# A change to a kernel

A Trainium2 kernel in raw Bass. Each change is traced through the code before it is run; then its result is given, and at the end why.

## The inputs

From the reference program:

~~~python
D_MODEL = 1024
BATCH = 1
SEQ = 128
DEPTH = 1
DEC_BATCH = 1
DEC_SEQ = 1024
PAST_LEN = 128
GRID_W = 64
MIX_WIDTH = D_MODEL
MLSTM_WIDTH = MIX_WIDTH // 2
FOURIER_WIDTH = MIX_WIDTH - MLSTM_WIDTH
MLSTM_HEADS = 4
HEAD_DIM = MLSTM_WIDTH // MLSTM_HEADS
FOURIER_GROUPS = 4
FOURIER_GROUP_DIM = FOURIER_WIDTH // FOURIER_GROUPS
CHUNK = 128
N_GATES = 4 * MLSTM_HEADS
OFF_Q = 0
OFF_K = MLSTM_WIDTH
OFF_V = 2 * MLSTM_WIDTH
OFF_O = 3 * MLSTM_WIDTH
OFF_G = 4 * MLSTM_WIDTH
OFF_F = OFF_G + N_GATES
IN_COLS = OFF_F + FOURIER_WIDTH
N_EXPERTS = 16
CAPACITY_FACTOR = 2
D_EXPERT = 2 * D_MODEL
N_MOD = 6
EPS = 1e-6
kernel_name = "hymba_mlstm_fnet_ec_moe_diffusion_step"
_drawn_inputs = setup_inputs
def setup_inputs(seed: int = 0) -> dict:
    key = jax.random.key(seed)
    ks = jax.random.split(key, 20)
    D, H, dh, E, F = D_MODEL, MLSTM_HEADS, HEAD_DIM, N_EXPERTS, D_EXPERT
    nrm = jax.random.normal
    b_in = 0.02 * nrm(ks[9], (DEPTH, IN_COLS), jnp.float32)
    fbias = jnp.linspace(3.0, 6.0, H, dtype=jnp.float32)
    b_in = b_in.at[:, OFF_G + H:OFF_G + 2 * H].add(fbias)
    b_in = b_in.at[:, OFF_G + 3 * H:OFF_G + 4 * H].add(fbias)
    return {
        "x_prompt": nrm(ks[0], (BATCH, SEQ, D), jnp.float32),
        "x_sample": nrm(ks[1], (DEC_BATCH, DEC_SEQ, D), jnp.float32),
        "state_C": 0.3 * nrm(ks[2], (DEC_BATCH, DEPTH, 2, H, dh, dh), jnp.float32),
        "state_n": 0.3 * nrm(ks[3], (DEC_BATCH, DEPTH, 2, H, dh), jnp.float32),
        "state_m": nrm(ks[4], (DEC_BATCH, DEPTH, 2, H), jnp.float32),
        "c": nrm(ks[5], (DEC_BATCH, D), jnp.float32),
        "c_ctx": nrm(ks[6], (D,), jnp.float32),
        "ada_w": 0.5 * D ** -0.5 * nrm(ks[7], (DEPTH, D, N_MOD * D), jnp.float32),
        "ada_b": 0.02 * nrm(ks[8], (DEPTH, N_MOD * D), jnp.float32),
        "norm1_g": 1.0 + 0.05 * nrm(ks[10], (DEPTH, D), jnp.float32),
        "norm2_g": 1.0 + 0.05 * nrm(ks[11], (DEPTH, D), jnp.float32),
        "w_in": D ** -0.5 * nrm(ks[12], (DEPTH, D, IN_COLS), jnp.float32),
        "b_in": b_in,
        "head_g": 1.0 + 0.05 * nrm(ks[13], (DEPTH, H, dh), jnp.float32),
        "w_out": MIX_WIDTH ** -0.5 * nrm(ks[14], (DEPTH, MIX_WIDTH, D), jnp.float32),
        "router_w": D ** -0.5 * nrm(ks[15], (DEPTH, D, E), jnp.float32),
        "exp_w1": D ** -0.5 * nrm(ks[16], (DEPTH, E, D, F), jnp.float32),
        "exp_w3": D ** -0.5 * nrm(ks[17], (DEPTH, E, D, F), jnp.float32),
        "exp_w2": F ** -0.5 * nrm(ks[18], (DEPTH, E, F, D), jnp.float32),
        "final_g": 1.0 + 0.05 * nrm(ks[19], (D,), jnp.float32),
    }
def setup_inputs(seed=0):
    import zlib
    import numpy as np
    out = dict(_drawn_inputs(seed))
    spreads = {}
    factors = {'state_C': 4.074, 'state_n': 8.0, 'state_m': 4.565, 'norm2_g': 5.025, 'head_g': 8.0}
    for name, (base, spread) in spreads.items():
        noise = np.random.default_rng([zlib.crc32(name.encode()), seed]).standard_normal(out[name].shape)
        drawn = base * np.exp(spread * noise) if base else spread * noise
        out[name] = __import__('jax').numpy.asarray(drawn.astype(out[name].dtype))
    for name, factor in factors.items():
        out[name] = (out[name] * factor).astype(out[name].dtype)
    return out
~~~

## The kernel

This version passes the check below. Parts that the changes do not touch are left out, as marked.

~~~python
from contextlib import ExitStack, contextmanager
import concourse.bass as bass
from concourse import mybir
from concourse.alu_op_type import AluOpType as ALU
ACT = mybir.ActivationFunctionType
AX = mybir.AxisListType
F32 = mybir.dt.float32
U32 = mybir.dt.uint32
P = 128
D = 1024
DT = D // P
PROMPT, LATENT = 128, 1024
ROWS = PROMPT + LATENT
TILES = ROWS // P
GRID_W = 64
GRID_H = LATENT // GRID_W
HEADS = 4
WIDTH = 512
HD = WIDTH // HEADS
# ... lines 20 to 24 left out
E = 16
# ... lines 26 to 43 left out
    def did(self, instruction, sem=None):
        sem = sem or self.own
        instruction.then_inc(sem, 1)
        self.count[sem.name] = self.count.get(sem.name, 0) + 1
        self.added[sem.name] = self.added.get(sem.name, 0) + 1
        self.latest = sem
    def settle(self):
        self.engine.wait_ge(self.latest, self.count[self.latest.name])
# ... lines 52 to 60 left out
def modulation(nc, g):
    NB, RING = MOD_COLS // 512, 3
    ctx = ExitStack()
    with ctx:
# ... lines 65 to 89 left out
        with nc.Block() as block:
# ... lines 91 to 116 left out
            def _(pe):
                pe.wait_ge(silu_done, 1)
                nc.tensor.transpose(ps_col[:, 0:32], vec_rows[:], g.ident[0:32, 0:32])
                nc.tensor.transpose(ps_col[:, 32:32 + MOD_T], bias_rows[:], g.ident[0:MOD_T, 0:MOD_T]).then_inc(vec_turned, 1)
# ... lines 121 to 185 left out
def projection(nc, g):
    ctx = ExitStack()
    with ctx:
# ... lines 189 to 226 left out
        with nc.Block() as block:
# ... lines 228 to 259 left out
            def _(pool):
                pool.wait_ge(weights_set, 2)
                def body(i, par, half):
                    pool.wait_ge(squares_summed, 2 * i + 2)
                    nc.gpsimd.tensor_tensor(ms[:, par, 2:3], ms[:, par, 1:2], g.minus_half[:, 0:1], ALU.pow).then_inc(rms_inverted, 1)
                tile_loop(pool, None, body)
            @block.scalar
            def _(act):
# ... lines 268 to 276 left out
                def body(i, par, half):
# ... lines 278 to 281 left out
                    for k in range(4, DT):
                        g.act.did(nc.scalar.activation(hT[:, par, k], ps_x[1][:, bass.ts(k - 4, P)], ACT.Identity,
                                                       scale=g.mod[:, grp, 0, k:k + 1], bias=g.mod[:, grp, 1, k:k + 1]), hT_ready_act)
# ... lines 285 to 305 left out
            def _(pe):
# ... lines 307 to 318 left out
                def body(i, par, half):
# ... lines 320 to 330 left out
                    def turn(j):
# ... lines 332 to 364 left out
            def _(dve):
# ... lines 366 to 374 left out
                def normed(i, par, half):
# ... lines 376 to 406 left out
def recurrence(nc, g):
    NR = 32 + HEADS
    ctx = ExitStack()
    with ctx:
# ... lines 411 to 452 left out
        with nc.Block() as block:
# ... lines 454 to 481 left out
            def _(act):
# ... lines 483 to 492 left out
                def keep_f(n):
# ... lines 494 to 496 left out
                    did(nc.scalar.activation(dst, bk[2 + n % 2][:, 0:P].rearrange("p (r c) -> p r c", c=8), ACT.Copy,
                                             scale=(LATENT * HD) ** -0.5), f_kept)
# ... lines 499 to 508 left out
                did(nc.scalar.activation(g.fuT[:, :, 0:P], bk[0][:].rearrange("p (a n) -> p a n", n=P), ACT.Copy,
                                         scale=(PROMPT * HD) ** -0.5), f_kept)
# ... lines 511 to 517 left out
            def _(pool):
                def weigh(n, par):
                    tile = TILES - n if n else 0
                    d = 1 if n else 0
                    pool.wait_ge(kv_loaded[par][d], 16 * ((n + 1) // 2 if n else 1))
                    if n >= 2:
                        pool.wait_ge(kv_summed, n - 1)
                    nc.gpsimd.tensor_tensor(wv[:, par, HEADS:LANES, 0:HD], kv[:, par, d, WIDTH:].rearrange("p (h v) -> p h v", v=HD),
                                            g.cols[:, 3, tile, HEADS:LANES, None].to_broadcast([P, HEADS, HD]), ALU.mult)
                    nc.gpsimd.tensor_copy(wv[:, par, HEADS:LANES, HD], g.cols[:, 3, tile, HEADS:LANES]).then_inc(wv_bwd, 1)
                pool.wait_ge(cols_kept, 8)
                for n in range(TILES - 1):
                    weigh(n, n % 2)
            @block.tensor
            def _(pe):
                pe.wait_ge(init_loaded, 32)
                for d in range(2):
                    for h in range(HEADS):
                        mm = nc.tensor.transpose(bk[4 + d][:, bass.ts(h, P)], c_init[:, HEADS * d + h], g.ident)
                mm = nc.tensor.transpose(bk[6][:, 0:LANES], n_init[:], g.ident[0:LANES, 0:LANES])
# ... lines 538 to 565 left out
                for q, row in enumerate((e_row, wi_row, em_row, t_row)):
                    for i in range(TILES):
                        mm = nc.tensor.transpose(bk[4 + q][:, NR * i:NR * i + NR], row[0:NR, bass.ts(i, P)], g.ident[0:NR, 0:NR])
# ... lines 569 to 589 left out
                for d in range(2):
                    for h in range(HEADS):
                        mm = nc.tensor.transpose(bk[(4, 0)[d]][:, bass.ts(h, P)], c_end[:, HEADS * d + h, 0:HD], g.ident)
                    mm.then_inc(end_turned, 1)
                nc.tensor.transpose(bk[2][0:LANES, 384:512], c_end[:, :, HD], g.ident).then_inc(end_turned, 1)
            @block.vector
            def _(dve):
                did, settle = g.dve.did, g.dve.settle
                TT, TS, STT = nc.vector.tensor_tensor, nc.vector.tensor_scalar, nc.vector.scalar_tensor_tensor
# ... lines 599 to 601 left out
                did(STT(t_row[:], f_row[:], -1.0, f_row[:], ALU.mult, ALU.max), f_abs_ready)
# ... lines 603 to 618 left out
                did(nc.vector.tensor_tensor_scan(b_row[FWD, :], keep[FWD, :], f_row[FWD, :], 0.0, ALU.mult, ALU.add))
                did(nc.vector.tensor_tensor_scan(b_row[BWD, ::-1], keep[BWD, ::-1], f_row[BWD, ::-1], 0.0, ALU.mult, ALU.add))
                settle()
                did(TT(e_row[:], g.gate_rows[0:64, :], b_row[:], ALU.subtract))
                did(TS(keep[:], keep[:], -1.0, HUGE, ALU.add, ALU.mult))
                settle()
                did(nc.vector.tensor_tensor_scan(g.m_row[FWD, :], keep[FWD, :], e_row[FWD, :], 0.0, ALU.add, ALU.max))
                did(nc.vector.tensor_tensor_scan(g.m_row[BWD, ::-1], keep[BWD, ::-1], e_row[BWD, ::-1], 0.0, ALU.add, ALU.max))
# ... lines 627 to 632 left out
                did(TS(m_new[:, 0:1], e_last[:, 0:1], 0.0, b_last[:, 0:1], ALU.max, ALU.add), m_new_ready)
                did(nc.vector.tensor_tensor_scan(m_new[FWD, 1:], e_last[FWD, 1:], b_last[FWD, 1:], m_init[FWD, :], ALU.max, ALU.add))
                did(nc.vector.tensor_tensor_scan(m_new[BWD, 1:][:, ::-1], e_last[BWD, 1:][:, ::-1], b_last[BWD, 1:][:, ::-1],
                                                 m_init[BWD, :], ALU.max, ALU.add))
# ... lines 637 to 646 left out
                did(TT(em_row[:], b_row[:], g.m_row[:], ALU.add), exponents_ready)
# ... lines 648 to 654 left out
                for q in range(4):
                    dve.wait_ge(cols_turned, q + 1)
                    src = bk[4 + q][:, 0:NR * TILES].rearrange("p (n c) -> p n c", c=NR)
                    for d in range(2):
                        did(TS(g.cols[:, q, :, HEADS * d:HEADS * d + HEADS], src[:, :, 32 * d:32 * d + HEADS],
                               K_SCALE if q == 3 else 1.0, None, ALU.mult), cols_kept)
# ... lines 661 to 663 left out
                def weigh(n, par):
                    dve.wait_ge(kv_loaded[par][0], 16 * (n // 2 + 1))
                    if n >= 2:
                        dve.wait_ge(kv_summed, n - 1)
                    did(TT(wv[:, par, 0:HEADS, 0:HD], kv[:, par, 0, WIDTH:].rearrange("p (h v) -> p h v", v=HD),
                           g.cols[:, 3, n, 0:HEADS, None].to_broadcast([P, HEADS, HD]), ALU.mult))
                    did(nc.vector.tensor_copy(wv[:, par, 0:HEADS, HD], g.cols[:, 3, n, 0:HEADS]), wv_fwd)
                weigh(0, 0)
                for n in range(TILES - 1):
                    par = n % 2
                    if n + 1 < TILES - 1:
                        weigh(n + 1, 1 - par)
# ... lines 676 to 678 left out
                    for r in range(LANES):
# ... lines 680 to 683 left out
                        else:
                            frm, to = (n, n + 1) if r < HEADS else (TILES - n, TILES - 1 - n)
                            did(STT(g.states[:, to, r], g.states[:, frm, r], carry[:, r, frm:frm + 1], src, ALU.mult, ALU.add), state_kept)
                settle()
def below(i, n):
    return isinstance(i, int) and i < n
def mixing(nc, g):
    ctx = ExitStack()
    with ctx:
# ... lines 693 to 701 left out
        hm, hm2 = sb("hm", [P, HEADS, HD]), sb("hm2", [P, HEADS, HD])
        hms = sb("hms", [P, HEADS])
        og, gain = sb("og", [P, WIDTH]), sb("gain", [P, WIDTH])
        head_g = sb("head_g_row", [P, WIDTH])
        mixT = sb("mixT", [P, 2, DT, P])
        x2 = sb("x2", [P, 2, D])
        xn2 = sb("xn2", [P, D])
        squares = ctx.enter_context(nc.sbuf_tensor("squares2", [P, 512], mybir.dt.bfloat16))
        ss = sb("ss", [P, 4])
        h2T = sb("h2T", [P, DT, P])
        router = sb("router", [P, DT, E])
        logits = sb("logits", [P, P])
        aff = sb("aff", [P, E])
        soft = sb("soft", [P, 4])
        def bank(name):
            return ctx.enter_context(nc.psum_tensor(name, [P, 512], F32))
        b_s, b_m = bank("b_s"), bank("b_m")
# ... lines 719 to 725 stand in the diff
        stream_stored = pair("stream_stored")
        normed_stored, consts_loaded, ones_set = sem("normed_stored"), sem("consts_loaded"), sem("ones_set")
        (scores_summed, m_spread, x_ready, w_ready, p_ready, inter_summed, inter_kept, intra_summed, comb_done,
         out_summed, out_kept, x2_ready, sq_summed, rms2_ready, xn2_ready, x2_turned, h2T_dve, h2T_act,
         logits_summed, logits_kept, logits_turned, negmax_ready, soft_exped, aff_ready, aff_turned, aff_kept,
         hm_ready, hm_turned, mix_act, mix_pool, og_exped, og_ready, gain_ready, hms_ready, rh_ready, ss_steps) = (
            sem(n) for n in (
                "scores_summed", "m_spread", "x_ready", "w_ready", "p_ready", "inter_summed", "inter_kept", "intra_summed",
                "comb_done", "out_summed", "out_kept", "x2_ready", "sq_summed", "rms2_ready", "xn2_ready", "x2_turned",
                "h2T_dve", "h2T_act", "logits_summed", "logits_kept", "logits_turned", "negmax_ready", "soft_exped",
                "aff_ready", "aff_turned", "aff_kept", "hm_ready", "hm_turned", "mix_act", "mix_pool", "og_exped",
                "og_ready", "gain_ready", "hms_ready", "rh_ready", "ss_steps"))
        def group(t):
            return 0 if below(t, 1) else 1
        def on(i, lag):
            return not below(i, lag) and not (isinstance(i, int) and i - lag >= TILES)
        def turns(engine, steps, turn, per=None):
            for i in range(5):
                turn(i, i % 2, i // 2)
            with (engine.Fori(0, 2) if steps is None else steps.loop(engine, 2, per)) as j:
                turn(j * 2 + 5, 1, j + 2)
                turn(j * 2 + 6, 0, j + 3)
            for i in range(9, TILES + 4):
                turn(i, i % 2, i // 2)
        with nc.Block() as block:
            @block.sync
            def _(sp):
                sp.dma_start(head_g[:], g.head_g.to_broadcast([P, WIDTH])).then_inc(consts_loaded, 16)
                sp.dma_start(router[:], g.router_w.rearrange("(k p) e -> p k e", p=P)).then_inc(consts_loaded, 16)
                def load(i, par, fresh):
                    if not fresh:
                        sp.wait_ge(inter_summed, 2 * i - 2)
                        sp.wait_ge(intra_summed, 2 * i - 2)
                        sp.wait_ge(og_exped, i - 1)
                    sp.dma_start(qk[:, par].rearrange("p h n -> p (h n)"), g.qkT[bass.ts(i, P), :]).then_inc(qk_loaded[par], 16)
                    sp.dma_start(va[:, par, :, 0:HD], g.kvo[bass.ts(i, P), WIDTH:2 * WIDTH].rearrange("p (h v) -> p h v", v=HD)).then_inc(v_loaded[par], 16)
                    sp.dma_start(o_in[:, par], g.kvo[bass.ts(i, P), 2 * WIDTH:3 * WIDTH]).then_inc(o_loaded[par], 16)
                def load_x(i, par):
                    sp.dma_start(x_in[:, par], g.x_rows(i)).then_inc(xr_loaded[par], 16)
                load(0, 0, True)
                load_x(0, 0)
                for n in range(DT // 2):
                    sp.dma_start(g.w_out_sb[:, 2 * n:2 * n + 2], g.w_out_src[:, 2 * n:2 * n + 2]).then_inc(g.w_out_loaded, 16)
                load_x(1, 1)
# ... lines 770 to 788 stand in the diff
                sp.wait_ge(normed_stored, 16 * TILES)
            @block.gpsimd
            def _(pool):
# ... lines 792 to 797 stand in the diff
                            pool.wait_ge(hm_ready, i)
                        nc.gpsimd.tensor_tensor(gain[:], og[:], head_g[:], ALU.mult).then_inc(gain_ready, 1)
                    if on(i, 2):
                        pool.wait_ge(sq_summed, 2 * i - 2)
                        if not below(i, 3):
                            pool.wait_ge(xn2_ready, i - 2)
                        nc.gpsimd.tensor_tensor(ss[:, 2:3], ss[:, 0:1], ss[:, 1:2], ALU.add).then_inc(ss_steps, 1)
                        pool.wait_ge(ss_steps, T * 2 + 1)
                        nc.gpsimd.tensor_tensor(ss[:, 2:3], ss[:, 2:3], g.eps[:], ALU.add).then_inc(ss_steps, 1)
# ... lines 807 to 814 stand in the diff
                turns(pool, None, turn)
            @block.scalar
            def _(act):
                did = g.act.did
                def front(i, par, half):
                    act.wait_ge(o_loaded[par], 16 * (half + 1))
                    if not below(i, 1):
                        act.wait_ge(gain_ready, i)
                    did(nc.scalar.activation(og[:], o_in[:, par], ACT.Exp, scale=-1.0), og_exped)
                def weigh(i, d):
                    act.wait_ge(x_ready, 2 * i + (d + 1))
                    did(nc.scalar.activation(wgt[:, d], wgt[:, d], ACT.Exp, scale=-1.0), w_ready)
                def inter(i, d):
                    act.wait_ge(inter_summed, 2 * i + (d + 1))
                    if not below(i, 1):
                        act.wait_ge(hm_ready, i)
                    for h in range(HEADS):
                        did(nc.scalar.activation(num[:, d, h], b_i[h // 2][:, VW * (h % 2):VW * (h % 2) + VW], ACT.Copy,
                                                 scale=g.cols[:, 1, i, HEADS * d + h:HEADS * d + h + 1] if isinstance(i, int)
                                                 else g.cols[:, 1, bass.ds(i, 1), HEADS * d + h]), inter_kept if h == HEADS - 1 else None)
                def square(i, par, h):
                    act.wait_ge(x2_ready, 2 * i + (h - 3))
                    if not below(i, 3):
                        act.wait_ge(rms2_ready, i - 2)
                    g.act.settle()
                    did(nc.scalar.activation(squares[:], x2[:, par, bass.ts(h, 512)], ACT.Square, scale=D ** -0.5, accum_out=ss[:, h:h + 1]), sq_summed)
                def turn(i, par, half):
# ... lines 842 to 866 stand in the diff
                            act.wait_ge(logits_summed, i - 3)
                        for k in range(4, DT):
# ... lines 869 to 875 stand in the diff
                def score(i, par, half):
# ... lines 877 to 892 stand in the diff
                    mm.then_inc(m_spread, 1)
                def inter(i, par, d):
                    if not below(2 * i + d, 1):
                        pe.wait_ge(inter_kept, 2 * i + d)
                    for h in range(HEADS):
                        mm = nc.tensor.matmul(b_i[h // 2][:, VW * (h % 2):VW * (h % 2) + VW], qk[:, par, h],
                                              g.states[:, i, HEADS * d + h] if isinstance(i, int) else
                                              g.states[:, bass.ds(i, 1), HEADS * d + h].rearrange("p a v -> p (a v)"), start=True, stop=True)
                    mm.then_inc(inter_summed, 1)
                def intra(i, par, half, d):
                    pe.wait_ge(p_ready, 2 * i + (d + 1))
                    pe.wait_ge(v_loaded[par], 16 * (half + 1))
                    if not below(2 * i + d, 1):
# ... lines 906 to 909 left out
                def project(i, par, h):
                    pe.wait_ge(mix_act, i - 1)
                    pe.wait_ge(mix_pool, i - 1)
                    if not below(i, 3):
                        pe.wait_ge(out_kept, 2 * i + (h - 5))
                    for k in range(DT):
                        mm = nc.tensor.matmul(b_z[h][:], mixT[:, par, k], g.w_out_sb[:, k, bass.ts(h, 512)], start=(k == 0), stop=(k == DT - 1))
                    mm.then_inc(out_summed, 1)
                def turn_rows(i):
                    pe.wait_ge(xn2_ready, i - 2)
                    if on(i, 2):
                        pe.wait_ge(out_kept, 2 * i - 2)
                    elif on(i, 4):
                        pe.wait_ge(soft_exped, i - 3)
                    for k in range(DT):
                        mm = nc.tensor.transpose(b_z[k // 4][:, bass.ts(k % 4, P)], xn2[:, bass.ts(k, P)], g.ident)
                    mm.then_inc(x2_turned, 1)
                def route(i):
                    pe.wait_ge(h2T_dve, i - 3)
                    pe.wait_ge(h2T_act, i - 3)
                    for k in range(DT):
                        mm = nc.tensor.matmul(ps_logits, router[:, k], h2T[:, k], start=(k == 0), stop=(k == DT - 1))
                    mm.then_inc(logits_summed, 1)
                pe.wait_ge(ones_set, 1)
                def turn(i, par, half):
                    if on(i, 0):
                        score(i, par, half)
                        spread(i, 0)
                    if on(i, 4):
                        route(i)
                    if on(i, 2):
                        if below(i, 3):
                            pe.wait_ge(g.w_out_loaded, 16 * (DT // 2))
                            pe.wait_ge(consts_loaded, 32)
                        project(i, par, 0)
# ... lines 945 to 959 stand in the diff
                        spread(i, 1)
                    if on(i, 2):
# ... lines 962 to 981 stand in the diff
                did, settle = g.dve.did, g.dve.settle
                TT, TS, STT = nc.vector.tensor_tensor, nc.vector.tensor_scalar, nc.vector.scalar_tensor_tensor
                COPY = nc.vector.tensor_copy
                did(nc.vector.memset(logits[:], 0.0))
                did(nc.vector.memset(va[:, :, :, HD], 1.0), ones_set)
                settle()
                def exponents(i, d):
                    dve.wait_ge(m_spread, 2 * i + (d + 1))
                    if not below(i, 1):
                        dve.wait_ge(intra_summed, 2 * i + (d - 1))
                    for h in range(HEADS):
                        e = g.cols[:, 0, i, HEADS * d + h:HEADS * d + h + 1] if isinstance(i, int) else g.cols[:, 0, bass.ds(i, 1), HEADS * d + h]
                        did(STT(wgt[:, d, h], b_m[:, bass.ts(h, P)], e, g.masks[:, bass.ts(d, P)], ALU.subtract, ALU.max),
                            x_ready if h == HEADS - 1 else None)
                def weighted(i, d):
                    dve.wait_ge(w_ready, 2 * i + (d + 1))
                    dve.wait_ge(scores_summed, i + 1)
                    did(TT(wgt[:, d], wgt[:, d], b_s[:].rearrange("p (h n) -> p h n", n=P), ALU.mult), p_ready)
                def residual(i, par, half, h):
                    grp = group(i - 2)
                    cols = bass.ts(h, 512)
                    dve.wait_ge(out_summed, 2 * i + (h - 3))
                    if h == 0:
                        dve.wait_ge(xr_loaded[par], 16 * half)
                        if not below(i, 4):
                            dve.wait_ge(stream_stored[par], 16 * half - 16)
                    did(TT(x2[:, par, cols], b_z[h][:], g.gate1[:, grp, cols], ALU.mult), out_kept)
                    settle()
                    did(TT(x2[:, par, cols], x2[:, par, cols], x_in[:, par, cols], ALU.add), x2_ready)
                def combine(i, d):
                    dve.wait_ge(inter_kept, 2 * i + (d + 1))
                    dve.wait_ge(intra_summed, 2 * i + (d + 1))
                    for b in range(2):
                        did(TT(num[:, d, 2 * b:2 * b + 2], num[:, d, 2 * b:2 * b + 2], b_n[b][:, 0:2 * VW].rearrange("p (h v) -> p h v", v=VW),
                               ALU.add), comb_done if b else None)
                def outputs(i):
                    settle()
# ... lines 1019 to 1031 stand in the diff
                    settle()
                    did(TT(hm[:], hm[:], hm2[:], ALU.add))
                    settle()
                    did(TT(hm2[:], hm[:], hm[:], ALU.mult))
                    settle()
# ... lines 1037 to 1060 stand in the diff
                        dve.wait_ge(logits_turned, i - 3)
# ... lines 1062 to 1097 stand in the diff
def routing(nc, g):
    ctx = ExitStack()
    with ctx:
        def sb(name, shape, dt=F32):
            return ctx.enter_context(nc.sbuf_tensor(name, shape, dt))
        left = sb("left", [E, LATENT])
        top, top_p = sb("top", [E, CAP_L]), sb("top_p", [E, CAP_P])
        at, at_p = sb("at", [E, CAP_L], U32), sb("at_p", [E, CAP_P], U32)
        at_f, at_pf = sb("at_f", [E, CAP_L]), sb("at_pf", [E, CAP_P])
        ps = [ctx.enter_context(nc.psum_tensor(f"ps_route{i}", [P, 512], F32)) for i in range(4)]
        picked, slots_turned = g.sem("picked"), g.sem("slots_turned")
        with nc.Block() as block:
# ... lines 1110 to 1114 left out
            def _(pe):
                pe.wait_ge(picked, 4)
                ident = g.ident[0:E, 0:E]
                nc.tensor.transpose(ps[0][:, 0:E], top[:], ident)
                nc.tensor.transpose(ps[1][:, 0:E], at_f[:], ident)
                nc.tensor.transpose(ps[2][0:CAP_P, 0:E], top_p[:], ident)
                nc.tensor.transpose(ps[3][0:CAP_P, 0:E], at_pf[:], ident).then_inc(slots_turned, 1)
            @block.vector
            def _(dve):
# ... lines 1124 to 1134 left out
                did(nc.vector.tensor_copy(left[:], g.aff_rows[:, PROMPT:]))
                pick(g.aff_rows[:, 0:PROMPT], top_p, at_p, CAP_P)
# ... lines 1137 to 1142 left out
                did(nc.vector.tensor_scalar(at_f[:], at_f[:], float(PROMPT), None, ALU.add), picked)
                did(nc.vector.tensor_copy(left[:, 0:1], at_pf[:, 0:1]), picked)
                dve.wait_ge(slots_turned, 1)
                did(nc.vector.tensor_copy(g.slot_gate[:], ps[0][:, 0:E]))
                did(nc.vector.tensor_copy(g.slot_row[:, 0:E], ps[1][:, 0:E]))
                did(nc.vector.tensor_copy(g.slot_gate_p[:], ps[2][0:CAP_P, 0:E]))
                did(nc.vector.tensor_copy(g.slot_row_p[:, 0:E], ps[3][0:CAP_P, 0:E]))
                settle()
def experts(nc, g):
    N = CAP_L + CAP_P
    ctx = ExitStack()
    with ctx:
# ... lines 1155 to 1172 left out
        with nc.Block() as block:
            @block.sync
            def _(sp):
# ... lines 1176 to 1179 left out
                with sp.Fori(1, E) as e:
# ... lines 1181 to 1185 left out
            def _(pool):
                def gather(e):
                    nc.gpsimd.indirect_dma_start(xe[:], None, g.normed, bass.IndirectOffsetOnAxis(ap=g.slot_row[:, e:e + 1], axis=0)).then_inc(gathered, 16)
                    nc.gpsimd.indirect_dma_start(xe_p[:], None, g.normed, bass.IndirectOffsetOnAxis(ap=g.slot_row_p[:, e:e + 1], axis=0)).then_inc(gathered, 16)
                nc.gpsimd.memset(free_mark[:], 0.0).then_inc(ye_free, 1)
                gather(0)
                for e in range(E):
                    pool.wait_ge(xe_turned, e + 1)
                    pool.wait_ge(gathered, 32 * (e + 1))
                    gather(min(e + 1, E - 1))
                    pool.wait_ge(ye_kept, 4 * (e + 1) + 1)
                    nc.gpsimd.indirect_dma_start(g.stream, bass.IndirectOffsetOnAxis(ap=g.slot_row[:, e:e + 1], axis=0), ye[:], None,
                                                 compute_op=ALU.add).then_inc(scattered, 16)
                    nc.gpsimd.indirect_dma_start(g.stream, bass.IndirectOffsetOnAxis(ap=g.slot_row_p[:, e:e + 1], axis=0), ye_p[:], None,
                                                 compute_op=ALU.add).then_inc(scattered, 16)
# ... lines 1201 to 1203 left out
            def _(act):
                did = g.act.did
                def keep_x():
                    for k in range(4):
                        src = ps_t[k // 2][:, N * (k % 2):N * (k % 2) + N]
                        for grp, cols in ((1, slice(0, CAP_L)), (0, slice(CAP_L, N))):
                            did(nc.scalar.activation(xeT[:, k, cols], src[:, cols], ACT.Identity, scale=g.mod[:, grp, 2, k:k + 1],
                                                     bias=g.mod[:, grp, 3, k:k + 1]), xT_act if k == 3 and grp == 0 else None)
                act.wait_ge(xe_turned, 1)
                keep_x()
                with act.Fori(0, E) as e:
# ... lines 1215 to 1220 left out
                    for d in range(DT):
                        act.wait_ge(y_done, e * DT + (d + 1))
                        for grp, cols in ((1, slice(0, CAP_L)), (0, slice(CAP_L, N))):
                            ins = nc.scalar.activation(yT[:, d, cols], ps_yy[d % 2][:, cols], ACT.Copy, scale=g.mod[:, grp, 4, d:d + 1])
# ... lines 1225 to 1227 left out
            def _(pe):
                def turn_x():
                    for k in range(DT):
                        nc.tensor.transpose(ps_t[k // 2][:, N * (k % 2):N * (k % 2) + CAP_L], xe[:, bass.ts(k, P)], g.ident)
                        mm = nc.tensor.transpose(ps_t[k // 2][:, N * (k % 2) + CAP_L:N * (k % 2) + N], xe_p[:, bass.ts(k, P)], g.ident[0:CAP_P, 0:CAP_P])
# ... lines 1233 to 1237 left out
                with pe.Fori(0, E) as e:
                    pe.wait_ge(xT_act, e + 1)
                    pe.wait_ge(xT_dve, e + 1)
                    for f in range(FT):
                        pe.wait_ge(h_kept, e * FT + (f + 1))
                        p, c = divmod(f, 2)
                        for w in range(2):
                            s, turn = g.slot(2 * p + w)
                            if c == 0:
                                pe.wait_ge(g.slot_loaded[s], e * 32 + 16 * (turn + 1))
# ... lines 1248 to 1256 left out
                    for d in range(DT):
                        pe.wait_ge(yT_kept, e * DT + (d + 1))
                        for f in range(FT):
                            s, turn = g.slot(16 + f // 2)
                            if d == 0 and f % 2 == 0:
                                pe.wait_ge(g.slot_loaded[s], e * 32 + 16 * (turn + 1))
# ... lines 1263 to 1270 left out
                    for h in range(2):
                        for k in range(4):
                            nc.tensor.transpose(ps_t[2 * h][:, bass.ts(k, P)], yT[:, 4 * h + k, 0:CAP_L], g.ident)
                        for k in range(4):
                            mm = nc.tensor.transpose(ps_t[2 * h + 1][0:CAP_P, bass.ts(k, P)], yT[:, 4 * h + k, CAP_L:N], g.ident)
                        mm.then_inc(y_turned, 1)
            @block.vector
            def _(dve):
# ... lines 1279 to 1284 left out
                def keep_x():
                    for k in range(4, DT):
                        src = ps_t[k // 2][:, N * (k % 2):N * (k % 2) + N]
                        for grp, cols in ((1, slice(0, CAP_L)), (0, slice(CAP_L, N))):
                            ins = nc.vector.tensor_scalar(xeT[:, k, cols], src[:, cols], g.mod[:, grp, 2, k:k + 1], g.mod[:, grp, 3, k:k + 1],
# ... lines 1290 to 1294 left out
                with dve.Fori(0, E) as e:
                    for f in range(FT):
                        dve.wait_ge(silu_ready, e * FT + (f + 1))
                        nc.vector.tensor_tensor(hT[:, f], silu[:, f % 2], ps_ab[f % 2][:, N:2 * N], ALU.mult).then_inc(h_kept, 1)
                    dve.wait_ge(xe_turned, e + 2)
                    keep_x()
                    for h in range(2):
# ... lines 1302 to 1304 left out
                        cols = bass.ts(h, 512)
                        nc.vector.tensor_scalar(ye[:, cols], ps_t[2 * h][:], g.slot_gate[:, bass.ds(e, 1)], None, ALU.mult).then_inc(ye_kept, 1)
                        nc.vector.tensor_scalar(ye_p[:, cols], ps_t[2 * h + 1][0:CAP_P, :], g.slot_gate_p[:, bass.ds(e, 1)], None,
                                                ALU.mult).then_inc(ye_kept, 1)
def finish(nc, g):
    ctx = ExitStack()
    with ctx:
# ... lines 1312 to 1322 left out
        with nc.Block() as block:
# ... lines 1324 to 1341 left out
            def _(pool):
                for i in range(TILES):
                    pool.wait_ge(summed, i + 1)
                    nc.gpsimd.tensor_tensor(rs[:, i:i + 1], ms[:, i:i + 1], g.eps[:], ALU.add).then_inc(inverted, 1)
                    pool.wait_ge(inverted, 2 * i + 1)
                    nc.gpsimd.tensor_tensor(rs[:, i:i + 1], rs[:, i:i + 1], g.minus_half[:, 0:1], ALU.pow).then_inc(inverted, 1)
# ... lines 1348 to 1416 left out
def build(nc, t, spans):
# ... lines 1418 to 1428 left out
    with ctx:
# ... lines 1430 to 1436 left out
        g.act = Steps(nc.scalar, sem("act_steps"))
        g.dve = Steps(nc.vector, sem("dve_steps"))
# ... lines 1439 to 1441 left out
        g.normed = dram("normed", [ROWS, D])
# ... lines 1443 to 1449 left out
        g.ident, g.dft_cols, g.dft_prompt, g.dft_chan_r, g.dft_chan_i = (
            part["ident"], part["dft_cols"], part["dft_prompt"], part["dft_chan_r"], part["dft_chan_i"])
# ... lines 1452 to 1455 left out
        g.minus_half = sb("minus_half", [P, HEADS])
        g.eps = sb("eps", [P, 1])
        g.aff_rows = sb("aff_rows", [E, ROWS])
# ... lines 1459 to 1461 left out
            g.cols = sb("cols", [P, 4, TILES, LANES], mixer)
# ... lines 1463 to 1524 left out
~~~

## The check

Each version is built for the chip and then run in the instruction-level simulator with its race detector on. The run must end, and the outputs must be finite and agree with the reference within bounds. A version can fail by a data race, a semaphore race, a deadlock, NaN or inf, wrong values, a read of memory that it has not written, or a refusal by the build. The simulator fills memory that was never written with NaN and refuses most reads of bytes that still belong to an earlier tile.

## Change 1, to the kernel above

~~~diff
--- before.py
+++ after.py
@@ -719,7 +719,7 @@
         b_n = [bank(f"b_n{i}") for i in range(2)]
         b_i = [bank(f"b_i{i}") for i in range(2)]
         b_z = [bank(f"b_z{i}") for i in range(2)]
-        ps_logits, ps_affT = b_z[1][0:E, 0:P], b_m[0:E, 0:P]
+        ps_logits, ps_affT = b_z[1][0:E, 0:P], b_s[0:E, 0:P]
         sem = g.sem
         pair = lambda name: [sem(f"{name}{i}") for i in range(2)]
         qk_loaded, v_loaded, o_loaded, xr_loaded = pair("qk_loaded"), pair("v_loaded"), pair("o_loaded"), pair("xr_loaded")
@@ -770,19 +770,20 @@
                 def turn(i, par, half):
                     if not (isinstance(i, int) and i >= TILES - 1):
                         load(i + 1, 1 - par, below(i, 1))
+                    if on(i, 3):
+                        sp.wait_ge(xn2_ready, i - 2)
+                        sp.dma_start(g.normed[bass.ts(i - 3, P), :], xn2[:]).then_inc(normed_stored, 16)
                     if on(i, 2):
                         sp.wait_ge(x2_ready, 2 * i - 2)
                         sp.dma_start(g.stream[bass.ts(i - 2, P), :], x2[:, par]).then_inc(stream_stored[par], 16)
                         if on(i, 0):
                             load_x(i, par)
-                        sp.wait_ge(xn2_ready, i - 1)
-                        sp.dma_start(g.normed[bass.ts(i - 2, P), :], xn2[:]).then_inc(normed_stored, 16)
                 for i in range(4):
                     turn(i, i % 2, i // 2)
                 with sp.Fori(2, 4) as j:
                     turn(j * 2, 0, j)
                     turn(j * 2 + 1, 1, j)
-                for i in range(8, TILES + 2):
+                for i in range(8, TILES + 3):
                     turn(i, i % 2, i // 2)
                 for par, n in ((0, 5), (1, 4)):
                     sp.wait_ge(stream_stored[par], 16 * n)
@@ -792,6 +793,9 @@
                 pool.wait_ge(consts_loaded, 32)
                 def turn(i, par, half):
                     T = i - 2
+                    if on(i, 1):
+                        pool.wait_ge(hms_ready, i)
+                        nc.gpsimd.tensor_tensor(hms[:], hms[:], g.minus_half[:], ALU.pow).then_inc(rh_ready, 1)
                     if on(i, 0):
                         pool.wait_ge(og_ready, i + 1)
                         if not below(i, 1):
@@ -807,8 +811,6 @@
                         pool.wait_ge(ss_steps, T * 2 + 2)
                         nc.gpsimd.tensor_tensor(ss[:, 3:4], ss[:, 2:3], g.minus_half[:, 0:1], ALU.pow).then_inc(rms2_ready, 1)
                     if on(i, 0):
-                        pool.wait_ge(hms_ready, i + 1)
-                        nc.gpsimd.tensor_tensor(hms[:], hms[:], g.minus_half[:], ALU.pow).then_inc(rh_ready, 1)
                         if not below(i, 2):
                             pool.wait_ge(out_summed, 2 * i - 2)
                         nc.gpsimd.tensor_copy(mixT[:, par, HEADS:DT], g.fuT[:, :, bass.ts(i, P)]).then_inc(mix_pool, 1)
@@ -842,25 +844,27 @@
                     if on(i, 0):
                         front(i, par, half)
                         weigh(i, 0)
+                        g.act.settle()
+                        did(nc.scalar.activation(og[:], og[:], ACT.Ln, bias=1.0))
+                        g.act.settle()
+                        did(nc.scalar.activation(og[:], og[:], ACT.Exp, scale=-1.0), og_ready)
                     if on(i, 4):
                         act.wait_ge(negmax_ready, i - 3)
                         if not below(i, 5):
                             act.wait_ge(aff_turned, i - 4)
                         did(nc.scalar.activation(aff[:], b_z[1][:, 0:E], ACT.Exp, bias=soft[:, 0:1], accum_out=soft[:, 1:2]), soft_exped)
+                    if on(i, 0):
+                        inter(i, 0)
                     if on(i, 2):
                         square(i, par, 0)
+                    if on(i, 0):
+                        weigh(i, 1)
+                        inter(i, 1)
                     if on(i, 1):
                         act.wait_ge(hm_turned, i)
                         if not below(i, 3):
                             act.wait_ge(out_summed, 2 * i - 4)
                         did(nc.scalar.activation(mixT[:, 1 - par, 0:HEADS], b_m[:].rearrange("p (h n) -> p h n", n=P), ACT.Copy), mix_act)
-                    if on(i, 0):
-                        inter(i, 0)
-                        weigh(i, 1)
-                    if on(i, 2):
-                        square(i, par, 1)
-                    if on(i, 0):
-                        inter(i, 1)
                     if on(i, 3):
                         act.wait_ge(x2_turned, i - 2)
                         if on(i, 4):
@@ -869,7 +873,9 @@
                             did(nc.scalar.activation(h2T[:, k], b_z[1][:, bass.ts(k - 4, P)], ACT.Identity,
                                                      scale=g.mod[:, group(i - 3), 2, k:k + 1], bias=g.mod[:, group(i - 3), 3, k:k + 1]),
                                 h2T_act if k == DT - 1 else None)
-                turns(act, g.act, turn, {"og_exped": 2, "w_ready": 4, "inter_kept": 4, "act_steps": 18, "sq_summed": 4,
+                    if on(i, 2):
+                        square(i, par, 1)
+                turns(act, g.act, turn, {"og_exped": 2, "og_ready": 2, "w_ready": 4, "inter_kept": 4, "act_steps": 20, "sq_summed": 4,
                                          "soft_exped": 2, "h2T_act": 2, "mix_act": 2})
             @block.tensor
             def _(pe):
@@ -877,16 +883,16 @@
                     pe.wait_ge(qk_loaded[par], 16 * (half + 1))
                     if not below(i, 1):
                         pe.wait_ge(p_ready, 2 * i)
+                    if not below(i, 5):
+                        pe.wait_ge(aff_kept, i - 4)
                     for h in range(HEADS):
                         mm = nc.tensor.matmul(b_s[:, bass.ts(h, P)], qk[:, par, HEADS + h], qk[:, par, h], start=True, stop=True)
                     mm.then_inc(scores_summed, 1)
                 def spread(i, d):
                     if not below(2 * i + d, 1):
                         pe.wait_ge(x_ready, 2 * i + d)
-                    if d == 0 and not below(i, 5):
-                        pe.wait_ge(aff_kept, i - 4)
-                    if d == 1 and not below(i, 1):
-                        pe.wait_ge(mix_act, i)
+                    if d == 0 and not below(i, 2):
+                        pe.wait_ge(mix_act, i - 1)
                     for h in range(HEADS):
                         mm = nc.tensor.matmul(b_m[:, bass.ts(h, P)], g.pick_lane[:, bass.ts(HEADS * d + h, P)],
                                               g.shared_rows[:, bass.ts(i, P)], start=True, stop=True)
@@ -945,15 +951,6 @@
                     if on(i, 4):
                         pe.wait_ge(logits_kept, i - 3)
                         nc.tensor.transpose(b_z[1][:, 0:P], logits[:], g.ident).then_inc(logits_turned, 1)
-                    if on(i, 1):
-                        pe.wait_ge(hm_ready, i)
-                        if on(i, 0):
-                            pe.wait_ge(x_ready, 2 * i + 1)
-                        else:
-                            pe.wait_ge(aff_kept, i - 4)
-                        for h in range(HEADS):
-                            mm = nc.tensor.transpose(b_m[:, bass.ts(h, P)], hm[:, h], g.ident)
-                        mm.then_inc(hm_turned, 1)
                     if on(i, 0):
                         inter(i, par, 0)
                         intra(i, par, half, 0)
@@ -962,20 +959,27 @@
                         if on(i, 4):
                             pe.wait_ge(soft_exped, i - 3)
                         project(i, par, 1)
+                    if on(i, 4):
+                        pe.wait_ge(aff_ready, i - 3)
+                        if on(i, 0):
+                            pe.wait_ge(p_ready, 2 * i + 2)
+                        else:
+                            pe.wait_ge(aff_kept, i - 4)
+                        nc.tensor.transpose(ps_affT, aff[:], g.ident).then_inc(aff_turned, 1)
                     if on(i, 0):
                         inter(i, par, 1)
                         intra(i, par, half, 1)
+                    if on(i, 1):
+                        pe.wait_ge(hm_ready, i)
+                        if on(i, 0):
+                            pe.wait_ge(x_ready, 2 * i + 2)
+                        else:
+                            pe.wait_ge(mix_act, i - 1)
+                        for h in range(HEADS):
+                            mm = nc.tensor.transpose(b_m[:, bass.ts(h, P)], hm[:, h], g.ident)
+                        mm.then_inc(hm_turned, 1)
                     if on(i, 3):
                         turn_rows(i)
-                    if on(i, 4):
-                        pe.wait_ge(aff_ready, i - 3)
-                        if on(i, 0):
-                            pe.wait_ge(x_ready, 2 * i + 2)
-                        elif on(i, 1):
-                            pe.wait_ge(mix_act, i)
-                        else:
-                            pe.wait_ge(aff_kept, i - 4)
-                        nc.tensor.transpose(ps_affT, aff[:], g.ident).then_inc(aff_turned, 1)
                 turns(pe, None, turn)
             @block.vector
             def _(dve):
@@ -1019,13 +1023,13 @@
                     nums = num[:].rearrange("p d h v -> p (d h) v")
                     did(STT(den[:], nums[:, :, HD], -1.0, nums[:, :, HD], ALU.mult, ALU.max))
                     settle()
-                    em = g.cols[:, 2, i] if isinstance(i, int) else g.cols[:, 2, bass.ds(i, 1)].rearrange("p a r -> p (a r)")
+                    em = g.cols[:, 2, i - 1] if isinstance(i, int) else g.cols[:, 2, bass.ds(i - 1, 1)].rearrange("p a r -> p (a r)")
                     did(TT(den[:], den[:], em, ALU.max))
                     settle()
                     did(nc.vector.reciprocal(den[:], den[:]))
                     settle()
-                    if not below(i, 1):
-                        dve.wait_ge(hm_turned, i)
+                    if not below(i, 2):
+                        dve.wait_ge(hm_turned, i - 1)
                     wide = [P, HEADS, HD]
                     did(TT(hm[:], num[:, 0, :, 0:HD], den[:, 0:HEADS, None].to_broadcast(wide), ALU.mult))
                     did(TT(hm2[:], num[:, 1, :, 0:HD], den[:, HEADS:, None].to_broadcast(wide), ALU.mult))
@@ -1037,24 +1041,28 @@
                     did(nc.vector.tensor_reduce(hms[:], hm2[:], AX.X, ALU.add))
                     settle()
                     did(TS(hms[:], hms[:], 1.0 / HD, EPS, ALU.mult, ALU.add), hms_ready)
-                    dve.wait_ge(gain_ready, i + 1)
+                    dve.wait_ge(gain_ready, i)
                     did(TT(hm[:], hm[:], gain[:].rearrange("p (h v) -> p h v", v=HD), ALU.mult))
                     settle()
-                    dve.wait_ge(rh_ready, i + 1)
+                    dve.wait_ge(rh_ready, i)
                     did(TT(hm[:], hm[:], hms[:, :, None].to_broadcast(wide), ALU.mult), hm_ready)
                 def turn(i, par, half):
                     if on(i, 0):
                         exponents(i, 0)
-                        dve.wait_ge(og_exped, i + 1)
-                        did(TS(og[:], og[:], 1.0, None, ALU.add))
                         weighted(i, 0)
-                        settle()
-                        did(nc.vector.reciprocal(og[:], og[:]), og_ready)
                     if on(i, 4):
                         dve.wait_ge(logits_summed, i - 3)
                         if not below(i, 5):
                             dve.wait_ge(logits_turned, i - 4)
                         did(COPY(logits[0:E, :], ps_logits), logits_kept)
+                    if on(i, 1):
+                        outputs(i)
+                    if on(i, 3):
+                        dve.wait_ge(rms2_ready, i - 2)
+                        if not below(i, 4):
+                            dve.wait_ge(x2_turned, i - 3)
+                            dve.wait_ge(normed_stored, 16 * i - 48)
+                        did(TS(xn2[:], x2[:, 1 - par], ss[:, 3:4], None, ALU.mult), xn2_ready)
                     if on(i, 2):
                         residual(i, par, half, 0)
                     if on(i, 4):
@@ -1062,36 +1070,28 @@
                         did(nc.vector.tensor_reduce(soft[:, 0:1], b_z[1][:, 0:E], AX.X, ALU.max, negate=True), negmax_ready)
                     if on(i, 0):
                         combine(i, 0)
+                        exponents(i, 1)
                     if on(i, 4):
                         dve.wait_ge(soft_exped, i - 3)
                         did(nc.vector.reciprocal(soft[:, 2:3], soft[:, 1:2]))
                         settle()
                         did(TS(aff[:], aff[:], soft[:, 2:3], None, ALU.mult), aff_ready)
                     if on(i, 0):
-                        exponents(i, 1)
                         weighted(i, 1)
                     if on(i, 2):
                         residual(i, par, half, 1)
-                    if on(i, 0):
-                        combine(i, 1)
+                    if on(i, 4):
+                        dve.wait_ge(aff_turned, i - 3)
+                        did(COPY(g.aff_rows[:, bass.ts(i - 4, P)], ps_affT), aff_kept)
                     if on(i, 3):
                         dve.wait_ge(x2_turned, i - 2)
                         for k in range(4):
                             did(TS(h2T[:, k], b_z[0][:, bass.ts(k, P)], g.mod[:, group(i - 3), 2, k:k + 1], g.mod[:, group(i - 3), 3, k:k + 1],
                                    ALU.mult, ALU.add), h2T_dve if k == 3 else None)
-                    if on(i, 4):
-                        dve.wait_ge(aff_turned, i - 3)
-                        did(COPY(g.aff_rows[:, bass.ts(i - 4, P)], ps_affT), aff_kept)
                     if on(i, 0):
-                        outputs(i)
-                    if on(i, 2):
-                        dve.wait_ge(rms2_ready, i - 1)
-                        if not below(i, 3):
-                            dve.wait_ge(x2_turned, i - 2)
-                            dve.wait_ge(normed_stored, 16 * i - 32)
-                        did(TS(xn2[:], x2[:, par], ss[:, 3:4], None, ALU.mult), xn2_ready)
+                        combine(i, 1)
                 turns(dve, g.dve, turn, {
-                    "dve_steps": 44, "x_ready": 4, "p_ready": 4, "og_ready": 2, "negmax_ready": 2, "out_kept": 4, "x2_ready": 4,
+                    "dve_steps": 42, "x_ready": 4, "p_ready": 4, "negmax_ready": 2, "out_kept": 4, "x2_ready": 4,
                     "comb_done": 4, "aff_ready": 2, "xn2_ready": 2, "aff_kept": 2, "h2T_dve": 2, "hms_ready": 2, "hm_ready": 2,
                     "logits_kept": 2})
                 settle()
~~~

### Trace

1. Hunks in diff order.
- `ps_affT` moves from bank `b_m` to `b_s`.
- SP: the `normed` store becomes tile i-3, placed before the stream store; tail to TILES+3.
- Pool: the `hms` pow moves to the head of the turn, under `on(i, 1)`.
- ACT: `og` gets Ln and Exp (`og_ready` moves here); `inter`, `weigh`, mix copy and `square` reordered; constants changed.
- PE: `score` waits `aff_kept`; `spread` waits `mix_act` only for d=0; `hm` and `aff` transposes move.
- DVE: `outputs` lags one tile (cols index i-1); `og` arithmetic leaves; `xn2` lags to tile i-3; `combine(i, 1)` goes last; constants changed.

2. `b_s`. Does anything overlap the aff transpose? In turn 4, `score(4)` fills `b_s`, DVE `weighted(4, 0/1)` reads it, and PE waits `p_ready, 2 * i + 2` = 10, the tenth increment, before the transpose. The copy gives `aff_kept` 1. `score(5)` waits `aff_kept` 1. Middle: turn 7 leaves `aff_kept` 4, `score(8)` waits 4. Tail: turn 9 waits `aff_kept` 5 (turn 8 gave it), and `p_ready` 18 was already awaited in turn 8. `aff` is [P,E], the output [E,P] from partition 0, so the shape is legal. All matmuls in `b_s` are single start/stop writes, so no partial sum is lost. Closed.

3. `b_m`. Order per turn: spread(i,0), spread(i,1), hm transpose. spread(i,1) waits `x_ready` 2i+1; the transpose waits `x_ready` 2i+2; the next spread(i+1,0) waits `mix_act` i, which ACT raises in turn i. Turn 1: no earlier `hm`, so `below(i, 2)` omits nothing. Turn 2 waits `mix_act` 1. Turn 9 has no spread and waits `mix_act` 8, given in turn 8. Every read of `b_m`, by DVE or ACT, is followed by a wait before PE writes again.

4. `outputs`. In turn i it handles tile i-1, with `g.cols[:, 2, i - 1]`; turn 1 reads column 0, turn 9 reads column 8, and the dynamic form uses `ds(i - 1, 1)`. Could ACT overwrite `num` first? ACT `inter(i, d)` waits `hm_ready, i`; `outputs(i)` in turn i raises it to i. `combine(i-1, 1)` precedes on DVE and `outputs` opens with `settle()`. The latest DVE increment there is a later instruction than `combine`; the Trainium skill says VectorE's queue is strict FIFO, and the wait on a later completion supplies the semaphore it demands for read-after-write.
`hm` overwrite: waits `hm_turned, i - 1`, raised by PE turn i-1. Correct.

5. Gain and `hms`. `outputs(i)` raises `hms_ready` to i; Pool waits i, raises `rh_ready` to i; DVE waits i. `gain` for tile i-1 came in Pool turn i-1 as `gain_ready` i. Pool overwrites `gain` in turn i after `hm_ready, i`. Does Pool hang at the head of turn i? Its turn i-1 needs `sq_summed` 2i-4 and `xn2_ready` i-3, both from turn i-1. DVE `outputs(i)` follows `weighted(i, 0)`, which needs ACT `front(i)`, waiting `gain_ready` i, already present. No cycle.

6. `og`. Exp(-o), then ln(1 + that), then exp of the negative is 1/(1+exp(-o)), the old value. RAW: the first settle waits on `w_ready` of the later `weigh(i, 0)`; ScalarE is strict FIFO, so that completion lies behind the Exp on `og`. The second settle is on Ln directly. WAR: `front(i)` waits `gain_ready, i`. o_in reload waits `og_exped, i - 1` unchanged. The argument of Ln is at least 1 and overflow needs -o above 88, which unit-scale projections do not approach. The table switching costs time only.
`bias=1.0` is a float bias; nothing printed shows the builder refusing it, and the skill allows immediates.

7. Loop constants. ACT per turn: inter 3+3, h2T 3, Ln 1 = 10, times 2 = 20. DVE: exponents 3+3, combine 1+1, outputs 3+2+1+1+1+1 = 9, soft reciprocal 1, h2T 3 = 21, times 2 = 42. `og_ready` is 2 on ACT and gone from DVE, so a single engine increments it.

8. `xn2`. Turn 3: `rms2_ready` 1 (Pool turn 2), reads `x2[:, 1 - par]` = slot 1; but tile 0 was written in turn 2, par 0.
Correction: turn 3 has par 1, so 1-par is 0, the slot of tile 0. `xn2_ready` = 1 = i-2. Turn 4 waits `x2_turned` 1 and `normed_stored` 16, both from turn 3. Last: turn 11 waits `rms2_ready` 9, given by Pool turn 10, and SP's range reaches 11, so `16 * TILES` arrives.
`ss[:, 3]`: Pool turn i waits `xn2_ready, i - 2` before overwriting. `ss[:, 0]`: square(i,0) waits `rms2_ready` i-2, from turn i-1. `x2` slot par rewritten by residual(i): its old tile i-4 was scaled by DVE in turn i-1, squared before `rms2_ready` i-3 and stored by `stream_stored`. Turn 4 wants 16 there. Clear.
One store is outstanding on `normed_stored`, since the next xn2 waits for the previous: no mixed increments.

9. `b_z`. Does the lag remove an implied order at `turn_rows`? It used to follow xn2; now it waits `out_kept, 2 * i - 2` explicitly, and residual(i,1) stands before h2T on DVE. Turn 11 is beyond `on(i, 2)` and uses `soft_exped` 8. `project(i, 0)` overwrites `b_z[0]` only after route has waited `h2T_dve` i-3 and `h2T_act` i-3; turn 3 has no earlier h2T. `project(i, 1)` waits `soft_exped`; ACT's exp itself follows `negmax_ready`, so both readers are done. `h2T`: DVE passed `logits_summed` i-3 and ACT waits it.

10. Cycle walk, middle turn i=6. PE: score waits p_ready 12; spread(6,0); DVE exponents; ACT weigh; DVE weighted, logits copy, outputs, xn2, residual 0. PE meanwhile routes, projects half 0, turns logits, inter/intra 0, spread 1. ACT: soft exp after negmax, inter 0 after `hm_ready` 6, square 0 after residual 0. DVE: combine 0, exponents 1, aff. ACT weigh 1; DVE weighted 1. PE project 1, then aff transpose on p_ready 14: nothing before weighted 1 needs PE inter 1. DVE residual 1, aff copy. PE inter/intra 1, hm transpose, turn_rows. ACT inter 1, mix, h2T, square 1. DVE h2T, combine 1. Pool then gets `sq_summed` 10 and finishes. SP waits `xn2_ready` 4 then `x2_ready` 10, both reached. Each wait points backward.

11. `mixT`: ACT writes slot 1-par for tile i-1 after `out_summed, 2 * i - 4` (project of tile i-3 in turn i-1). Pool's slot waits 2i-2. `aff`: ACT waits `aff_turned, i - 4`. The wait inside `intra` on line 906 onward is left out; combine order (i,0),(i,1),(i+1,0) is preserved, so a count on it keeps its meaning.

12. No fault found. The riskiest new access is the aff transpose into `b_s`, closed by `p_ready, 2 * i + 2` before it and `aff_kept, i - 4` in `score` after it. Next is the lagged read of `num`, closed by `hm_ready, i` in ACT's `inter`. Residual doubt lies with the float bias of Ln and the omitted lines. The forecast is a pass.

Verdict before the run: it passes the check (chance of passing: 90 in 100).

### Result

The version passed the check.

## Why change 1 passed

A near version failed with a data race:

~~~text
RaceCondition: Single-core race (core 0)
READ(og) without proper synchronization with prior op WRITE(og) which is Activation instruction #181, but this READ is only synchronized with Activation instructions through #180.
Prior Instruction I-2531 : ACT Activation wait:S[o_loaded0]>=16 out=[dt.float32@og_set:[[512, 128], [1, 512]]] in=[dt.float32@o_in_set:[[1024, 128], [1, 512]], 0, -1, 0] func=ActivationFunctionType.Exp  update:S[og_exped]++1
Current Instruction I-2534 : ACT Activation out=[dt.float32@og_set:[[512, 128], [1, 512]]] in=[dt.float32@og_set:[[512, 128], [1, 512]], 1, 1, 0] func=ActivationFunctionType.Ln  update:S[act_steps]++1
~~~

From that version to this one:

~~~diff
--- before.py
+++ after.py
@@ -845,4 +845,5 @@
                         front(i, par, half)
                         weigh(i, 0)
+                        g.act.settle()
                         did(nc.scalar.activation(og[:], og[:], ACT.Ln, bias=1.0))
                         g.act.settle()
~~~

The easiest place to break is `og` on ACT. In the kernel before the change, DVE did `dve.wait_ge(og_exped, i + 1)` before it touched `og`. The change moves that arithmetic to ACT, and the wait goes with the old lines. Now `front` writes `og` with Exp, `weigh(i, 0)` runs on `wgt`, and Ln reads `og` on the same queue.

The added `g.act.settle()` waits for the count of the latest `did`, which is `w_ready` from `weigh(i, 0)`. That activation was issued after the Exp, and the Trainium skill gives ScalarE a strict FIFO queue, so the wait covers both. A second settle stands between Ln and the last Exp.

The near version lacks only the first settle. Its message names the pair: Exp I-2531, Activation #181, writes `og`, and Ln I-2534 reads it while synchronized only through #180. The deciding rule is the message's: program order on one engine does not order a read after a write. The Trainium skill agrees that such a pair needs a semaphore. It measured stale reads for other ScalarE and VectorE pairs, and on VectorE one intervening op removed them. Here `weigh(i, 0)` intervenes, so the near version's effect on a chip is not run.

The other moves have their waits: `aff_kept, i - 4` guards `b_s`, `mix_act, i - 1` guards `b_m`, and `hm_ready, i` guards `num`.

The trace in hindsight. The forecast was right. Step 6 decided it: it named the settle on `w_ready` and the FIFO order behind it, although step 12 ranked the `b_s` transpose as riskier. One false phrase: step 8 says "`x2[:, 1 - par]` = slot 1"; in turn 3 `par` is 1, so it is slot 0, as the step itself then corrects. Step 9 also misstates a change: `turn_rows` is not in the diff, so it waited `out_kept, 2 * i - 2` before the change too, and it still waits `xn2_ready, i - 2`. Its conclusion stands. The recounts hold: 20 and 42 `act_steps` and `dve_steps`, `p_ready` 10 in turn 4, `normed_stored` 16 in turn 4, and the SP range ending at turn 11. The result settles the doubts over `bias=1.0` and over overflow in Exp for the tested inputs. Step 6 guessed the size of `o_in`, and step 11 rested on left-out lines of `intra`.

To carry over. When arithmetic on a buffer moves onto the engine that writes it, the old cross-engine wait disappears with it. Check that a wait covering the write's completion stands before the first read, even with another instruction between them.
